# A change to a kernel

A Trainium2 kernel in raw Bass. Each change is traced through the code before it is run; then its result is given, and at the end why.

## The inputs

From the reference program:

~~~python
D_MODEL = 1024
BATCH = 1
SEQ = 256
DEPTH = 1
N_DIFF_HEADS = 8
DIFF_HEAD_DIM = 64
DIFF_V_DIM = 2 * DIFF_HEAD_DIM
DIFF_WIDTH = N_DIFF_HEADS * DIFF_V_DIM
POOL_WINDOWS = (2, 4, 8, 16)
N_POOL_GROUPS = len(POOL_WINDOWS)
POOL_GROUP_DIM = 128
POOL_WIDTH = N_POOL_GROUPS * POOL_GROUP_DIM
N_BRANCHES = 2
IN_COLS = 3 * DIFF_WIDTH + POOL_WIDTH + N_BRANCHES * D_MODEL
ROPE_THETA = 500000.0
ROT_DIM = DIFF_HEAD_DIM // 4
Q_BLOCK = 128
N_EXPERTS = 32
TOP_K = 4
D_FF_EXPERT = D_MODEL
SWIGLU_ALPHA = 1.702
SWIGLU_LIMIT = 7.0
NORM_EPS = 1e-6
SUBLN_EPS = 1e-5
N_MOD = 6
NEG_BIG = -1e30
kernel_name = "hybrid_diffattn_pool_moe_block"
_drawn_inputs = setup_inputs
def setup_inputs(seed: int = 0) -> dict:
    key = jax.random.key(seed)
    ks = jax.random.split(key, 26)
    L, D, E, F = DEPTH, D_MODEL, N_EXPERTS, D_FF_EXPERT
    def nrm(k, shape, s):
        return jax.random.normal(k, shape, jnp.float32) * s
    x = nrm(ks[0], (BATCH, SEQ, D), 1.0)
    c = nrm(ks[1], (BATCH, D), 1.0)
    positions = (jax.random.randint(ks[2], (BATCH, 1), 0, 1024) + jnp.arange(SEQ)[None, :]).astype(jnp.int32)
    return {
        "x": x,
        "c": c,
        "positions": positions,
        "w_ada": nrm(ks[3], (L, D, N_MOD * D), D ** -0.5),
        "b_ada": nrm(ks[4], (L, N_MOD * D), 0.01),
        "g_pre_mix": 1.0 + nrm(ks[5], (L, D), 0.05),
        "w_in": nrm(ks[6], (L, D, IN_COLS), D ** -0.5),
        "lambda_q1": nrm(ks[7], (L, DIFF_HEAD_DIM), 0.1),
        "lambda_k1": nrm(ks[8], (L, DIFF_HEAD_DIM), 0.1),
        "lambda_q2": nrm(ks[9], (L, DIFF_HEAD_DIM), 0.1),
        "lambda_k2": nrm(ks[10], (L, DIFF_HEAD_DIM), 0.1),
        "g_subln": 1.0 + nrm(ks[11], (L, DIFF_V_DIM), 0.05),
        "w_pool": nrm(ks[12], (L, N_POOL_GROUPS, POOL_GROUP_DIM, POOL_GROUP_DIM), POOL_GROUP_DIM ** -0.5),
        "pool_scale": 1.0 + nrm(ks[13], (L, POOL_WIDTH), 0.1),
        "w_proj_a": nrm(ks[14], (L, DIFF_WIDTH, D), DIFF_WIDTH ** -0.5),
        "w_proj_b": nrm(ks[15], (L, POOL_WIDTH, D), POOL_WIDTH ** -0.5),
        "w_out": nrm(ks[16], (L, D, D), D ** -0.5),
        "g_post_mix": 1.0 + nrm(ks[17], (L, D), 0.05),
        "g_pre_ffn": 1.0 + nrm(ks[18], (L, D), 0.05),
        "w_router": nrm(ks[19], (L, D, E), D ** -0.5),
        "b_router": nrm(ks[20], (L, E), 0.01),
        "w_exp1": nrm(ks[21], (L, E, D, 2 * F), D ** -0.5),
        "b_exp1": nrm(ks[22], (L, E, 2 * F), 0.01),
        "w_exp2": nrm(ks[23], (L, E, F, D), F ** -0.5),
        "b_exp2": nrm(ks[24], (L, E, D), 0.01),
        "g_post_ffn": 1.0 + nrm(ks[25], (L, D), 0.05),
    }
def setup_inputs(seed=0):
    import zlib
    import numpy as np
    out = dict(_drawn_inputs(seed))
    spreads = {}
    factors = {'lambda_k1': 64.832,
     'lambda_q2': 3.535,
     'lambda_k2': 12.501,
     'b_router': 3.191,
     'b_exp1': 8.0,
     'b_exp2': 8.0,
     'lambda_q1': 18.384}
    for name, (base, spread) in spreads.items():
        noise = np.random.default_rng([zlib.crc32(name.encode()), seed]).standard_normal(out[name].shape)
        drawn = base * np.exp(spread * noise) if base else spread * noise
        out[name] = __import__('jax').numpy.asarray(drawn.astype(out[name].dtype))
    for name, factor in factors.items():
        out[name] = (out[name] * factor).astype(out[name].dtype)
    return out
~~~

## The kernel

This version passes the check below. Parts that the changes do not touch are left out, as marked.

~~~python
from contextlib import ExitStack
import numpy as np
import concourse.bass as bass
from concourse import mybir
F32 = mybir.dt.float32
I32 = mybir.dt.int32
F32R = mybir.dt.float32r
BF16 = mybir.dt.bfloat16
ALU = mybir.AluOpType
ACT = mybir.ActivationFunctionType
AX = mybir.AxisListType
P = 128
D = 1024
T = 256
NT = T // P
KD = D // P
# ... lines 17 to 25 left out
E = 32
# ... lines 27 to 33 left out
LAM_INIT = 0.2
SCALE = DH ** -0.5
BIG = 1e30
IN_COLS = 3 * D + POOL_W + 2 * D
PI = float(np.float32(np.pi))
SLOTS = 128
MAX_ROUNDS = T // SLOTS
ITEMS = E + TOPK * T // SLOTS + 1
COLS = 512
NSLOT = 4
RAW_SLOTS = 3
SLOT = KD * COLS
C_IDENT = 0
C_MASK = C_IDENT + P
# ... lines 48 to 60 left out
def pool_bands():
    s, q = np.arange(T)[:, None], np.arange(T)[None, :]
# ... lines 63 to 65 left out
        for tt in range(NT):
# ... lines 67 to 77 left out
W1_CHUNKS = 4
W2_CHUNKS = 2
CH = W1_CHUNKS + W2_CHUNKS
KH = KD // 2
HALF_CHUNK = KH * COLS
HI_RING, LO_RING = 4, 3
HALVES = 2 * CH
PARTS = 3
# ... lines 86 to 100 left out
def turn_parts():
    rest, parts = 2 * np.pi, []
    for bits in (10, 10, 24):
        scale = 2.0 ** (bits - 1 - np.floor(np.log2(rest)))
# ... lines 105 to 108 left out
def block_kernel(nc, A, out):
    w_ada, w_in = A["w_ada"][0], A["w_in"][0]
    w1, w2 = A["w_exp1"][0], A["w_exp2"][0]
    with ExitStack() as ctx:
        def sb(name, shape, dt=F32):
            return ctx.enter_context(nc.sbuf_tensor(name, shape, dt))
        def sem(name):
            return ctx.enter_context(nc.semaphore(name))
        ring = sb("ring", [P, NSLOT, SLOT])
        x = sb("x", [P, NT, D])
        consts = sb("consts", [P, C_COLS])
        gt = sb("gt", [P, 2, D])
        ones = sb("ones", [P, P])
        st = sb("st", [P, 16])
        root = sb("root", [P, 3, NT * H])
        b1p = sb("b1p", [PARTS * E, 2 * FF], BF16)
        pick = sb("pick", [PARTS * E, E, P], BF16)
        pick1 = sb("pick1", [PARTS * E, E])
        ident_b = sb("ident_b", [P, P], BF16)
# ... lines 128 to 136 stand in the diff
        def pre(name, shape, dt=F32):
            return before.enter_context(nc.sbuf_tensor(name, shape, dt))
        with ExitStack() as before:
            hT = pre("hT", [P, KD, T])
            qk = pre("qk", [P, NT, 2 * D])
            qkT = pre("qkT", [P, 2 * H, T])
            v = pre("v", [P, NT, D])
            u = pre("u", [P, NT, POOL_W])
            gates = pre("gates", [P, NT, 2 * D])
# ... lines 146 to 152 left out
            pos_i = pre("pos_i", [P, NT], I32)
# ... lines 154 to 156 left out
            junk = pre("junk", [P, D])
# ... lines 158 to 161 left out
            sm = pre("sm", [P, 2, 2, T])
            out_ss = pre("out_ss", [P, 2 * NT])
            nbias = pre("nbias", [P, 2, 2])
            rsum = pre("rsum", [P, 2, 2])
            rinv = pre("rinv", [P, 2, 2])
            attT = pre("attT", [P, 2, NT, P])
# ... lines 168 to 185 stand in the diff
        xe_lo = sb("xe_lo", [P, KD, SLOTS], F32R)
        act_t = sb("act_t", [P, FF])
        aT_hi = sb("aT_hi", [P, FB, SLOTS], F32R)
        aT_lo = sb("aT_lo", [P, FB, SLOTS], F32R)
# ... lines 190 to 197 stand in the diff
        def bank(b):
            return ps[b - 4][:, :] if b >= 4 else ps_s[b // 2][:, b % 2, :]
        qk_flat = qk[:, :, :].rearrange("p a b -> p (a b)")
        xn = qk_flat[:, 0:NT * D].rearrange("p (a b) -> p a b", a=NT)
        o = xn
        mixed = xn
        mg = qk_flat[:, NT * D:2 * NT * D].rearrange("p (a b) -> p a b", a=NT)
# ... lines 205 to 207 left out
        squares = qkT_flat[:, 0:2 * NT * COLS].rearrange("p (a b) -> p a b", a=2 * NT)
        oT = qkT[:, 0:KD, :]
        g_flat = gates[:, :, :].rearrange("p a b -> p (a b)")
        dT = g_flat[:, 0:NG * T].rearrange("p (g t) -> p g t", g=NG)
        b1raw = v[:, :, :].rearrange("p a b -> p (a b)")[0:PARTS * E, :]
# ... lines 213 to 219 stand in the diff
        ident = consts[:, C_IDENT:C_IDENT + P]
        def raw_chunk(j):
            return ring[:, j % RAW_SLOTS, :]
        chunk_loaded = [sem(f"chunk{j}_loaded") for j in range(CH)]
# ... lines 224 to 246 left out
        b2_loaded = sem("b2_loaded")
# ... lines 248 to 279 left out
        h2_part1 = sem("h2_part1")
        h2_ready = sem("h2_ready")
        logits_done = sem("logits_done")
        mask_ready = sem("mask_ready")
        ex_ready = sem("ex_ready")
        comb_ready = sem("comb_ready")
        comb_turned = sem("comb_turned")
# ... lines 287 to 292 stand in the diff
        hi_ready = sem("hi_ready")
        lo_ready = sem("lo_ready")
        l1_used = sem("l1_used")
# ... lines 296 to 301 left out
        gathered = sem("gathered")
        xe_hi_ready = sem("xe_hi_ready")
        xe_lo_ready = sem("xe_lo_ready")
# ... lines 305 to 311 stand in the diff
        prel_ready = sem("prel_ready")
        y_ready = sem("y_ready")
        g_act_ready = sem("g_act_ready")
# ... lines 315 to 318 left out
        def _(sp):
            def source(kind, b):
                if kind == "ada":
                    return w_ada[:, b * COLS:(b + 1) * COLS].rearrange("(k p) n -> p k n", p=P)
                if kind == "in":
                    return w_in[:, b * COLS:(b + 1) * COLS].rearrange("(k p) n -> p k n", p=P)
                if kind == "pa":
                    return A["w_proj_a"][0][:, b * COLS:(b + 1) * COLS].rearrange("(k p) n -> p k n", p=P)
                if kind == "pb":
                    return A["w_proj_b"][0].rearrange("(k p) n -> p k n", p=P)
                return A["w_out"][0][:, b * COLS:(b + 1) * COLS].rearrange("(k p) n -> p k n", p=P)
            def wait_used(n):
                kind, b = CHUNKS[n]
                if kind == "ada" and b in ADA_COLS:
                    sp.wait_ge(mod_done, b + 1)
                elif kind == "in" and b < Z_EARLY:
                    sp.wait_ge(z_done, NT * (b + 1))
                elif (kind, b) in FILL_CHUNKS:
                    sp.wait_ge(fill_done, FILL_LAST[(kind, b)] + 1)
                elif kind == "pa":
                    sp.wait_ge(proj_a_done, NT * (b + 1))
                elif kind == "pb":
                    sp.wait_ge(proj_b_done, 2 * NT)
                else:
                    sp.wait_ge(out_done, NT + b + 1)
            def load_expert(e, j):
# ... lines 345 to 348 left out
                sp.dma_start(raw_chunk(j).rearrange("p (k n) -> p k n", n=COLS), src.rearrange("a (k p) n -> p (a k) n", p=P)).then_inc(chunk_loaded[j], 16)
# ... lines 350 to 357 left out
            ):
                sp.dma_start(dst, src).then_inc(rows_loaded, 16)
            def load(n):
# ... lines 361 to 365 left out
                sp.dma_start(dst, source(kind, b)).then_inc(slot_loaded[n % NSLOT], 16)
            load(0)
            for tt in range(NT):
                sp.dma_start(x[:, tt, :], A["x"][0, tt * P:(tt + 1) * P, :]).then_inc(x_loaded, 16)
# ... lines 370 to 373 left out
            for part in range(PARTS):
                sp.dma_start(b1raw[part * E:(part + 1) * E, :], A["b_exp1"][0]).then_inc(b1_loaded, 16)
            for dst, src in (
                (lams[:, 0, :], A["lambda_q1"].broadcast_to((P, DH))),
                (lams[:, 1, :], A["lambda_k1"].broadcast_to((P, DH))),
                (lams[:, 2, :], A["lambda_q2"].broadcast_to((P, DH))),
                (lams[:, 3, :], A["lambda_k2"].broadcast_to((P, DH))),
            ):
                sp.dma_start(dst, src).then_inc(head_loaded, 16)
            for dst, src in (
                (gt[:, 0, :], A["b_ada"][:, 2 * D:3 * D].broadcast_to((P, D))),
                (gt[:, 1, :], A["b_ada"][:, 5 * D:6 * D].broadcast_to((P, D))),
                (br[:, :], A["b_router"].broadcast_to((P, E))),
# ... lines 387 to 389 left out
            ):
                sp.dma_start(dst, src).then_inc(vec_loaded, 16)
            for n in range(6, NPRE):
                load(n)
            for j in range(CH):
                if j < RAW_SLOTS:
                    wait_used(NPRE - NSLOT + j)
                else:
# ... lines 398 to 404 stand in the diff
                    sp.wait_ge(lo_ready, n * HALVES + 2 * (CH + j - RAW_SLOTS + 1))
                    load_expert(e, j)
            for tt in range(NT):
                sp.wait_ge(y_ready, tt + 1)
                sp.dma_start(out[0, tt * P:(tt + 1) * P, :], y_sb[:, tt, :]).then_inc(stored, 16)
            sp.wait_ge(stored, 16 * NT)
        @block.tensor
        def _(pe):
# ... lines 413 to 416 left out
            def turn(src, done, group, b):
                for kk in range(2):
                    for tt in range(NT):
                        at = kk * T + tt * P
                        last = nc.tensor.transpose(bank(b)[:, at:at + P],
                                                   src[:, tt, (2 * group + kk) * P:(2 * group + kk + 1) * P], ident)
                last.then_inc(done, 1)
            def product(dst, lhs, rhs, k_tiles):
                for k in range(k_tiles):
                    last = nc.tensor.matmul(dst, lhs(k), rhs(k), start=(k == 0), stop=(k == k_tiles - 1))
                return last
# ... lines 428 to 430 left out
            nc.tensor.transpose(bank(0)[:, 0:R_ALL], rows[:, :], ident[0:R_ALL, 0:R_ALL]).then_inc(rows_turned, 1)
# ... lines 432 to 529 left out
            for i in range(2 * NT):
                half, tt = i // NT, i % NT
                product(bank(4 + i), lambda g: yT[:, g, tt * P:(tt + 1) * P],
                        lambda g: chunk(n, NG)[:, g, half * COLS:(half + 1) * COLS], NG).then_inc(proj_b_done, 1)
# ... lines 534 to 537 left out
            for i in range(2 * NT):
# ... lines 539 to 541 left out
                product(bank(i), lambda k: hT[:, k, tt * P:(tt + 1) * P], lambda k: chunk(m)[:, k, :],
# ... lines 543 to 546 left out
            for j in range(4):
                pe.wait_ge(h2T_ready, 2 * (j + 1))
                for tt in range(NT):
                    for kk in range(2):
                        k = 2 * j + kk
                        last = nc.tensor.transpose(bank(j)[:, (tt * 2 + kk) * P:(tt * 2 + kk + 1) * P],
                                                   hT[:, k, tt * P:(tt + 1) * P], ident)
                last.then_inc(h2_back, 1)
            for tt in range(NT):
                last = product(bank(4)[:, tt * E:(tt + 1) * E], lambda k: hT[:, k, tt * P:(tt + 1) * P],
                               lambda k: wr[:, k, :], KD)
            last.then_inc(logits_done, 1)
            pe.wait_ge(mask_ready, 1)
# ... lines 560 to 579 stand in the diff
                    k = half * KH + kk
                    for part in range(PARTS):
                        for tt in range(NT):
                            last = nc.tensor.matmul(bank(6 + half)[:, kk * SLOTS:(kk + 1) * SLOTS],
                                                    hp[:, part, tt, k * P:(k + 1) * P], onehot[:, tt, :],
                                                    start=(part == 0 and tt == 0), stop=(part == PARTS - 1 and tt == NT - 1))
                last.then_inc(gathered, 1)
            def chunk_product(j, n, hi, lo, e):
                dst = bank(4 + j % 2)[:, :]
                if j < W1_CHUNKS:
                    nc.tensor.matmul(dst, pick[:, bass.ds(e, 1), :].rearrange("p a t -> p (a t)"),
                                     b1p[:, j * COLS:(j + 1) * COLS], start=True, stop=False)
                for half in range(2):
                    unit = 2 * j + half
                    pe.wait_ge(lo_ready, n * HALVES + (unit + 1))
                    if half and j == W1_CHUNKS:
                        pe.wait_ge(aT_hi_ready, n * 2 + 2)
                        pe.wait_ge(aT_lo_ready, n * 2 + 2)
                    for kk in range(KH):
                        k = half * KH + kk
                        w_h = w_hi[:, unit % HI_RING, kk * COLS:(kk + 1) * COLS]
                        w_l = w_lo[:, unit % LO_RING, kk * COLS:(kk + 1) * COLS]
                        nc.tensor.matmul(dst, hi[:, k, :], w_h, start=(k == 0 and j >= W1_CHUNKS), stop=False)
                        nc.tensor.matmul(dst, hi[:, k, :], w_l, start=False, stop=False)
                        last = nc.tensor.matmul(dst, lo[:, k, :], w_h, start=False, stop=(k == KD - 1))
                    last.then_inc(half_done, 1)
            def turn_activations(j, n):
                pe.wait_ge(a_ready, n * W1_CHUNKS + (j + 1))
                for f in range(2 * j, 2 * j + 2):
                    last = nc.tensor.transpose(bank(6 + j // 2)[:, (f % 4) * SLOTS:(f % 4 + 1) * SLOTS],
                                               act_t[:, f * P:(f + 1) * P], ident)
                if j % 2:
                    last.then_inc(a_turned, 1)
# ... lines 613 to 643 stand in the diff
                        for part in range(PARTS):
                            for tt in range(NT):
                                last = nc.tensor.matmul(bank(7)[:, T:T + 1], onehot[:, tt, :], cp[:, tt, part, bass.ds(e, 1)],
                                                        start=(part == 0 and tt == 0),
                                                        stop=(part == PARTS - 1 and tt == NT - 1))
                        last.then_inc(sel_turned, 1)
                    if j >= 1:
                        if j == 3:
                            pe.wait_ge(sel_ready, n + 2)
                        turn_activations(j - 1, n)
                if ahead:
                    pe.wait_ge(aT_hi_ready, n * 2 + 1)
                    pe.wait_ge(aT_lo_ready, n * 2 + 1)
                    gather(n + 2, 0)
                turn_activations(3, n)
                for j in range(W1_CHUNKS, CH):
                    pe.wait_ge(l1_used, n * W1_CHUNKS + (j - 1))
                    if j == W1_CHUNKS:
                        pe.wait_ge(aT_hi_ready, n * 2 + 1)
                        pe.wait_ge(aT_lo_ready, n * 2 + 1)
                    chunk_product(j, n, aT_hi, aT_lo, e)
                    if ahead and j == W1_CHUNKS:
                        gather(n + 2, 1)
# ... lines 667 to 673 stand in the diff
        def _(act):
            def copy(dst, src):
                return nc.scalar.activation(dst, src, ACT.Copy)
# ... lines 677 to 680 left out
            for i in range(Z_EARLY * NT):
# ... lines 682 to 687 left out
                dst = (qk[:, tt, b * COLS:(b + 1) * COLS] if b < 4 else
                       v[:, tt, (b - 4) * COLS:(b - 3) * COLS] if b < 6 else u[:, tt, :])
                copy(dst, bank(i % 4)[:, :]).then_inc(z_copied, 1)
            for j in range(8):
                act.wait_ge(qk_turned, j + 1)
                copy(qkT[:, 2 * j:2 * j + 2, :], bank(4 + j % 4)[:, :]).then_inc(qkT_ready, 1)
            for r, gain in enumerate(("g_post_mix", "g_post_ffn")):
                act.dma_start(gpost[:, r, :], A[gain].broadcast_to((P, D))).then_inc(gpost_loaded, 16)
            for j in range(2):
                act.wait_ge(pool_done, j + 1)
                copy(dT[:, 2 * j:2 * j + 2, :], bank(j)[:, :]).then_inc(pool_copied, 1)
# ... lines 699 to 708 left out
            for i in range(UNITS + 2):
                if i < UNITS:
                    exponents(i)
                if i < FILL_ACT:
                    b, tt = FILLS[i][0][1] - Z_EARLY, FILLS[i][1]
                    act.wait_ge(fill_done, i + 1)
                    copy(gates[:, tt, b * COLS:(b + 1) * COLS], bank(6 + i % 2)[:, :]).then_inc(fill_act, 1)
                if 1 <= i <= UNITS:
# ... lines 717 to 721 left out
                    copy(attT[:, j % 2, 0:n, :], bank(4)[:, 0:n * P]).then_inc(attT_ready, 1)
                if i >= 2:
# ... lines 724 to 728 left out
                    copy(o[:, tt, h * DV:(h + 1) * DV], bank(5)[:, 0:DV]).then_inc(o_copied, 1)
            for tt in range(NT):
                nc.scalar.activation(gates[:, tt, :], gates[:, tt, :], ACT.Sigmoid).then_inc(gates_ready, 1)
            for j in range(4):
                act.wait_ge(o_turned, j + 1)
                nc.scalar.activation(oT[:, 2 * j:2 * j + 2, :], bank(4 + j)[:, :], ACT.Copy,
                                     scale=gsub[:, 0:1]).then_inc(oT_ready, 1)
            for j in range(4):
                act.wait_ge(m_turned, j + 1)
                copy(hT[:, 2 * j:2 * j + 2, :], bank(4 + j)[:, :]).then_inc(mT_ready, 1)
# ... lines 739 to 742 left out
            for j in range(4):
                act.wait_ge(h2_back, j + 1)
                copy(hp[:, 0, :, 2 * j * P:(2 * j + 2) * P], bank(j)[:, :].rearrange("p (t c) -> p t c", t=NT)
                     ).then_inc(h2_part1, 1)
            act.wait_ge(mg_ready, 2 * NT)
            act.dma_start(b2, A["b_exp2"][0]).then_inc(b2_loaded, 16)
            act.wait_ge(mask_ready, 1)
            for tt in range(NT):
# ... lines 751 to 759 stand in the diff
                    if j < CH:
                        act.wait_ge(chunk_loaded[j], n * 16 + 16)
# ... lines 762 to 778 stand in the diff
                    nc.scalar.activation(sg[:, :], zg[:, :], ACT.Sigmoid, scale=ALPHA).then_inc(sig_ready, 1)
                def weights(unit):
                    if ahead or unit < HALVES:
                        rounded_weights(unit, n)
                for j in range(CH):
                    if j == 3:
                        sigmoid(j)
                    weights(2 * j + 5)
                    if j < 3:
                        sigmoid(j)
                    if j == 1:
                        act.wait_ge(sel_turned, n + 1)
                        copy(wslot[:, :], bank(7)[:, T:T + 1])
                        copy(selT[:, :], bank(7)[:, 0:T]).then_inc(sel_ready, 1)
                        act.wait_ge(sel_ready, n + 2)
                    if j == 2:
                        act.wait_ge(a_turned, n * 2 + 1)
                        copy(aT_hi[:, 0:FB // 2, :], bank(6)[:, :]).then_inc(aT_hi_ready, 1)
                    if j == 3:
                        if ahead:
                            rounded_tokens(n * 2 + 3, 0)
                        act.wait_ge(a_turned, n * 2 + 2)
# ... lines 801 to 809 stand in the diff
            with act.Fori(0, last_item) as n:
                item(n, True)
            item(last_item, False)
            act.wait_ge(y_done, 1)
            for tt in range(NT):
                nc.scalar.activation(y_junk, ps_s[tt][:, :, :].rearrange("p a b -> p (a b)"), ACT.Square,
                                     accum_out=st[:, 6 + tt:7 + tt]).then_inc(y_squared, 1)
                act.wait_ge(y_squared, tt + 1)
        @block.vector
        def _(dve):
            steps = [0]
            def step(ins):
                steps[0] += 1
                ins.then_inc(dve_step, 1)
                dve.wait_ge(dve_step, steps[0])
# ... lines 825 to 851 left out
            for tt in range(NT):
                nc.vector.tensor_scalar(xn[:, tt, :], x[:, tt, :], st[:, tt:tt + 1], None, ALU.mult).then_inc(xn_ready, 1)
# ... lines 854 to 892 left out
            for tt in range(NT):
# ... lines 894 to 902 left out
                nc.vector.tensor_tensor(t2, rope_tmp[:, 2], rope_tmp[:, 3], ALU.add).then_inc(roped, 1)
# ... lines 904 to 918 left out
            def mask_scores(i):
# ... lines 920 to 925 left out
                nc.vector.tensor_tensor(sm[:, b, :, 0:n], ps_s[b][:, :, 0:n], causal, ALU.add).then_inc(scores_copied, 1)
# ... lines 927 to 929 left out
            def combine(i):
# ... lines 931 to 936 left out
                nc.vector.scalar_tensor_tensor(sm[:, b, 0, 0:n], sm[:, b, 0, 0:n], rinv[:, b, 0:1],
                                               sm[:, b, 1, 0:n], ALU.mult, ALU.add).then_inc(att_ready, 1)
# ... lines 939 to 976 left out
            for i in range(2 * NT):
# ... lines 978 to 981 left out
                part = mg[:, tt, half * COLS:(half + 1) * COLS]
                nc.vector.tensor_tensor(part, part, junk[:, 0:COLS], ALU.add).then_inc(mg_ready, 1)
# ... lines 984 to 998 left out
            step(nc.vector.memset(logit[:, :, E:E + 8], SENTINEL))
            step(nc.vector.memset(ones[:, :], 1.0))
            dve.wait_ge(logits_done, 1)
            step(nc.vector.tensor_tensor(logit[:, :, 0:E], bank(4)[:, 0:NT * E].rearrange("p (t e) -> p t e", t=NT),
                                         br[:, :].unsqueeze(1).broadcast_to((P, NT, E)), ALU.add))
            for tt in range(NT):
                step(nc.vector.max(top8[:, tt, :], logit[:, tt, :]))
            step(nc.vector.memset(top8[:, :, TOPK:8], SENTINEL))
            for tt in range(NT):
                step(nc.vector.match_replace(repl[:, tt, :], top8[:, tt, :], logit[:, tt, :], TAKEN))
            step(nc.vector.tensor_scalar(negtop[:, :], top8[:, :, 0], -1.0, None, ALU.mult))
            nc.vector.tensor_tensor(mask[:, :, :], repl[:, :, 0:E], logit[:, :, 0:E], ALU.not_equal
                                    ).then_inc(mask_ready, 1)
            dve.wait_ge(mask_ready, 1)
            dve.wait_ge(ex_ready, NT)
            step(nc.vector.tensor_tensor(ex[:, :, :], ex[:, :, :], mask[:, :, :], ALU.mult))
            step(nc.vector.tensor_reduce(wsum[:, :], ex[:, :, :], AX.X, ALU.add))
# ... lines 1016 to 1074 stand in the diff
                for tt in range(NT):
# ... lines 1076 to 1084 stand in the diff
                                        w_hi[:, unit % HI_RING, :].bitcast(F32), ALU.subtract).then_inc(lo_ready, 1)
            def rest_tokens(count, half):
                dve.wait_ge(xe_hi_ready, count)
# ... lines 1088 to 1094 stand in the diff
                rest_weights(unit, 0)
            def item(n, ahead):
                def link(ins):
# ... lines 1098 to 1104 stand in the diff
                    nc.vector.tensor_scalar(zg[:, :], z[:, 0:COLS:2], LIMIT, None, ALU.min).then_inc(gate_ready, 1)
                    nc.vector.tensor_scalar(zu[:, :], z[:, 1:COLS:2], LIMIT, -LIMIT, ALU.min, ALU.max
                                            ).then_inc(l1_used, 1)
                def activate(j):
                    dve.wait_ge(sig_ready, n * W1_CHUNKS + (j + 1))
                    dve.wait_ge(gate_ready, n * W1_CHUNKS + (j + 1))
                    dve.wait_ge(l1_used, n * W1_CHUNKS + (j + 1))
                    nc.vector.tensor_tensor(zg[:, :], zg[:, :], sg[:, :], ALU.mult).then_inc(g_act_ready, 1)
                    dve.wait_ge(g_act_ready, n * W1_CHUNKS + (j + 1))
                    nc.vector.scalar_tensor_tensor(act_t[:, j * 2 * P:(j + 1) * 2 * P], zu[:, :], 1.0, zg[:, :],
                                                   ALU.add, ALU.mult).then_inc(a_ready, 1)
                def rest_activations(half):
                    dve.wait_ge(aT_hi_ready, n * 2 + (half + 1))
# ... lines 1118 to 1123 stand in the diff
                for j in range(CH):
                    if j < 3:
                        clamp(j)
                        weights(2 * j + 4)
                        activate(j)
                        if j == 2:
                            rest_activations(0)
                            if ahead:
                                e = dve.value_load(item_e_i[0:1, bass.ds(n + 1, 1)], min_val=0, max_val=E - 1)
                                one_hot(e, n + 1, link)
                        weights(2 * j + 5)
                    elif j == 3:
                        clamp(j)
                        activate(j)
                        if ahead:
                            rest_tokens(n * 2 + 3, 0)
# ... lines 1140 to 1149 stand in the diff
            item(last_item, False)
            dve.wait_ge(y_squared, NT)
            inverse_rms(st[:, 6:6 + NT], D, EPS)
            for tt in range(NT):
                y = ps_s[tt][:, :, :].rearrange("p a b -> p (a b)")
                step(nc.vector.scalar_tensor_tensor(y_sb[:, tt, :], y, st[:, 6 + tt:7 + tt], gt[:, 1, :],
                                                    ALU.mult, ALU.mult))
                nc.vector.tensor_tensor(y_sb[:, tt, :], y_sb[:, tt, :], x[:, tt, :], ALU.add).then_inc(y_ready, 1)
        @block.gpsimd
        def _(pool):
            steps = [0]
            def step(ins):
                steps[0] += 1
                ins.then_inc(pool_step, 1)
                pool.wait_ge(pool_step, steps[0])
            pool.wait_ge(b1_loaded, 16 * PARTS)
            step(nc.gpsimd.tensor_copy(b1p[:, :], b1raw))
            for part in range(1, PARTS):
                own = slice(part * E, (part + 1) * E)
# ... lines 1169 to 1196 left out
~~~

## The check

Each version is built for the chip and then run in the instruction-level simulator with its race detector on. The run must end, and the outputs must be finite and agree with the reference within bounds. A version can fail by a data race, a semaphore race, a deadlock, NaN or inf, wrong values, a read of memory that it has not written, or a refusal by the build. The simulator fills memory that was never written with NaN and refuses most reads of bytes that still belong to an earlier tile. The race detector takes semaphore waits and drains, with what follows from them, as order. Queue order serves between TensorE's matmuls and transposes, except in the row-tile case below; on another engine it does not order a compute instruction's write after an earlier compute instruction's read, whatever the distance. It also counts as data races, when nothing orders them, two engines on one PSUM bank and 32-partition quadrant, reads included; two matmuls from different row tiles of one tiling mode into one bank and quadrant; and two Pool instructions in which different Q7 cores both read or both write the same 16 partitions, the cores being counted from each operand's start partition. A wait on an engine's compute instruction covers its earlier compute instructions. Most reads of SBUF or PSUM bytes last written under another tensor's name are refused, padding included.

## Change 1, to the kernel above

~~~diff
--- before.py
+++ after.py
@@ -128,9 +128,17 @@
         hp = sb("hp", [P, PARTS, NT, D], BF16)
         cp = sb("cp", [P, NT, PARTS, E], BF16)
         posm = sb("posm", [P, NT, E])
+        logit = sb("logit", [P, NT, E + 8])
+        mask = sb("mask", [P, NT, E])
+        ex = sb("ex", [P, NT, E])
+        comb = sb("comb", [P, NT, E])
+        combT = sb("combT", [E, T])
+        rounds = sb("rounds", [E, 1])
+        cum = sb("cum", [E, 1])
+        before_n = sb("before_n", [E, 2 * ITEMS + 1])
         item_base = sb("item_base", [P, ITEMS])
         item_e_i = sb("item_e_i", [P, ITEMS], I32)
-        last_i = sb("last_i", [P, E], I32)
+        last_i = sb("last_i", [P, 1], I32)
         pool_mark = sb("pool_mark", [P, 1])
         prel = sb("prel", [P, NT])
         onehot = sb("onehot", [P, NT, SLOTS], BF16)
@@ -168,18 +176,10 @@
             ss_h = pre("ss_h", [P, NT, H])
             wr = pre("wr", [P, KD, E])
             br = pre("br", [P, E])
-            logit = pre("logit", [P, NT, E + 8])
             top8 = pre("top8", [P, NT, 8])
             repl = pre("repl", [P, NT, E + 8])
-            mask = pre("mask", [P, NT, E])
-            ex = pre("ex", [P, NT, E])
             negtop = pre("negtop", [P, NT])
             wsum = pre("wsum", [P, NT])
-            comb = pre("comb", [P, NT, E])
-            combT = pre("combT", [E, T])
-            cum = pre("cum", [P, 2, E])
-            rounds = pre("rounds", [P, E])
-            item_e = pre("item_e", [P, ITEMS])
         w_hi = sb("w_hi", [P, HI_RING, HALF_CHUNK], F32R)
         w_lo = sb("w_lo", [P, LO_RING, HALF_CHUNK], F32R)
         xe_hi = sb("xe_hi", [P, KD, SLOTS], F32R)
@@ -190,8 +190,9 @@
         zg = sb("zg", [P, COLS // 2])
         zu = sb("zu", [P, COLS // 2])
         sg = sb("sg", [P, COLS // 2])
-        ye = sb("ye", [P, D])
-        selT = sb("selT", [P, T])
+        ye_hi = sb("ye_hi", [P, D], F32R)
+        ye_lo = sb("ye_lo", [P, D], F32R)
+        selT = sb("selT", [P, T], F32R)
         wslot = sb("wslot", [P, 1])
         ps = [ctx.enter_context(nc.psum_tensor(f"ps{b}", [P, COLS], F32)) for b in range(4)]
         ps_s = [ctx.enter_context(nc.psum_tensor(f"pss{b}", [P, 2, COLS], F32)) for b in range(2)]
@@ -213,7 +214,6 @@
         wpool = g_flat[:, 1536:2048].rearrange("p (g d) -> p g d", g=NG)
         bands = g_flat[:, 2048:4096].rearrange("p (a g t) -> p a g t", a=NT, g=NG)
         yT = u[:, :, :].rearrange("p a b -> p (a b)").rearrange("p (g t) -> p g t", g=NG)
-        le = hT[:, :, :].rearrange("p a b -> p (a b)")[:, 0:ITEMS * E].rearrange("p (n e) -> p n e", e=E)
         b2 = g_flat[0:E, 3072:4096]
         y_sb = ring[:, 0, 0:NT * D].rearrange("p (a b) -> p a b", a=NT)
         y_junk = ring[:, 1, 0:D]
@@ -287,6 +287,10 @@
         combT_ready = sem("combT_ready")
         places_done = sem("places_done")
         items_ready = sem("items_ready")
+        rounds_ready = sem("rounds_ready")
+        rounds_summed = sem("rounds_summed")
+        before_ready = sem("before_ready")
+        before_done = sem("before_done")
         tables_ready = sem("tables_ready")
         pool_step = sem("pool_step")
         half_done = sem("half_done")
@@ -305,7 +309,8 @@
         onehot_ready = sem("onehot_ready")
         sel_turned = sem("sel_turned")
         sel_ready = sem("sel_ready")
-        ye_ready = sem("ye_ready")
+        ye_hi_ready = sem("ye_hi_ready")
+        ye_lo_ready = sem("ye_lo_ready")
         y_done = sem("y_done")
         y_squared = sem("y_squared")
         dve_step = sem("dve_step")
@@ -398,7 +403,7 @@
                     sp.wait_ge(lo_ready, 2 * (j - RAW_SLOTS + 1))
                 load_expert(0, j)
             sp.wait_ge(items_ready, 1)
-            last_item = sp.value_load(last_i[0:1, E - 1:E], min_val=E - 1, max_val=ITEMS - 2)
+            last_item = sp.value_load(last_i[0:1, 0:1], min_val=E - 1, max_val=ITEMS - 2)
             with sp.Fori(0, last_item) as n:
                 e = sp.value_load(item_e_i[0:1, bass.ds(n + 1, 1)], min_val=0, max_val=E - 1)
                 for j in range(CH):
@@ -560,20 +565,14 @@
             tri = consts[:, C_TRI:C_TRI + P]
             product(bank(5)[:, 0:E], lambda s: tri, lambda s: mask[:, 0, :], 1)
             product(bank(5)[:, E:2 * E], lambda s: (ones[:, :], tri)[s], lambda s: mask[:, s, :], 2)
-            product(bank(5)[:, 2 * E:3 * E], lambda s: ones[:, :], lambda s: mask[:, s, :], 2).then_inc(places_done, 1)
-            pe.wait_ge(comb_ready, 1)
-            for tt in range(NT):
-                last = nc.tensor.transpose(bank(6)[0:E, tt * P:(tt + 1) * P], comb[:, tt, :], ident)
-            last.then_inc(comb_turned, 1)
-            pe.wait_ge(combT_ready, 1)
-            pe.wait_ge(b2_loaded, 16)
-            pe.wait_ge(h2_ready, 4)
-            for i in range(2 * NT):
-                tt, half = i // 2, i % 2
-                last = nc.tensor.matmul(bank(i)[:, :], combT[:, tt * P:(tt + 1) * P],
-                                        b2[:, half * COLS:(half + 1) * COLS], start=True, stop=False,
-                                        skip_group_check=True)
-            last.then_inc(half_done, LO_RING)
+            product(bank(5)[0:E, 2 * E:2 * E + 1], lambda s: mask[:, s, :], lambda s: ones[:, 0:1], NT
+                    ).then_inc(places_done, 1)
+            pe.wait_ge(rounds_ready, 1)
+            nc.tensor.matmul(bank(5)[0:E, 3 * E:3 * E + 1], tri[0:E, 0:E], rounds[:, :], start=True, stop=True
+                             ).then_inc(rounds_summed, 1)
+            pe.wait_ge(before_ready, 1)
+            nc.tensor.matmul(bank(5)[:, 4 * E:4 * E + 2 * ITEMS + 1], ones[0:E, :], before_n[:, :], start=True, stop=True
+                             ).then_inc(before_done, 1)
             def gather(count, half):
                 pe.wait_ge(onehot_ready, count)
                 for kk in range(KH):
@@ -613,31 +612,41 @@
             def scatter(last_one):
                 for i in range(2 * NT):
                     tt, half = i // 2, i % 2
-                    last = nc.tensor.matmul(bank(i)[:, :], selT[:, tt * P:(tt + 1) * P],
-                                            ye[:, half * COLS:(half + 1) * COLS], start=False, stop=last_one,
-                                            skip_group_check=True)
+                    for part in (ye_hi, ye_lo):
+                        last = nc.tensor.matmul(bank(i)[:, :], selT[:, tt * P:(tt + 1) * P],
+                                                part[:, half * COLS:(half + 1) * COLS], start=False,
+                                                stop=last_one and part is ye_lo, skip_group_check=True)
                 if last_one:
                     last.then_inc(y_done, 1)
+            pe.wait_ge(comb_ready, 1)
+            for tt in range(NT):
+                last = nc.tensor.transpose(bank(4)[0:E, tt * P:(tt + 1) * P], comb[:, tt, :], ident)
+            last.then_inc(comb_turned, 1)
+            for half in range(2):
+                gather(1, half)
+            pe.wait_ge(combT_ready, 1)
+            pe.wait_ge(b2_loaded, 16)
+            pe.wait_ge(h2_ready, 4)
+            for i in range(2 * NT):
+                tt, half = i // 2, i % 2
+                nc.tensor.matmul(bank(i)[:, :], combT[:, tt * P:(tt + 1) * P],
+                                 b2[:, half * COLS:(half + 1) * COLS], start=True, stop=False, skip_group_check=True)
             pe.wait_ge(items_ready, 1)
             pe.wait_ge(tables_ready, 1)
-            last_item = pe.value_load(last_i[0:1, E - 1:E], min_val=E - 1, max_val=ITEMS - 2)
-            for half in range(2):
-                gather(1, half)
+            last_item = pe.value_load(last_i[0:1, 0:1], min_val=E - 1, max_val=ITEMS - 2)
             def item(n, ahead):
                 e = pe.value_load(item_e_i[0:1, bass.ds(n, 1)], min_val=0, max_val=E - 1)
                 pe.wait_ge(xe_hi_ready, n * 2 + 2)
                 pe.wait_ge(xe_lo_ready, n * 2 + 2)
                 for j in range(W1_CHUNKS):
                     if j < 2:
-                        pe.wait_ge(ye_ready, n * 2 + (j + 1))
+                        pe.wait_ge(ye_lo_ready, n * 2 + (j + 1))
                     else:
                         pe.wait_ge(l1_used, n * W1_CHUNKS + (j - 1))
                     chunk_product(j, n, xe_hi, xe_lo, e)
-                    if j == 0:
-                        pe.wait_ge(ye_ready, n * 2 + 2)
+                    if j == 1:
                         pe.wait_ge(sel_ready, n + 1)
                         scatter(False)
-                    if j == 1:
                         for tt in range(NT):
                             nc.tensor.matmul(bank(7)[:, tt * P:(tt + 1) * P], onehot[:, tt, :], ident_b[:, :],
                                              start=True, stop=True)
@@ -667,7 +676,7 @@
             with pe.Fori(0, last_item) as n:
                 item(n, True)
             item(last_item, False)
-            pe.wait_ge(ye_ready, last_item * 2 + 4)
+            pe.wait_ge(ye_lo_ready, last_item * 2 + 4)
             pe.wait_ge(sel_ready, last_item + 2)
             scatter(True)
         @block.scalar
@@ -751,9 +760,7 @@
                 nc.scalar.activation(ex[:, tt, :], logit[:, tt, 0:E], ACT.Exp,
                                      bias=negtop[:, tt:tt + 1]).then_inc(ex_ready, 1)
             act.wait_ge(comb_turned, 1)
-            copy(combT[:, :], bank(6)[0:E, 0:T]).then_inc(combT_ready, 1)
-            act.wait_ge(items_ready, 1)
-            last_item = act.value_load(last_i[0:1, E - 1:E], min_val=E - 1, max_val=ITEMS - 2)
+            copy(combT[:, :], bank(4)[0:E, 0:T]).then_inc(combT_ready, 1)
             def rounded_weights(unit, n):
                 j, half = unit // 2, unit % 2
                 if half == 0:
@@ -762,17 +769,21 @@
                     else:
                         act.wait_ge(chunk_loaded[j - CH], n * 16 + 32)
                 if unit >= HI_RING:
-                    act.wait_ge(half_done, n * HALVES + (unit - HI_RING + 1 + LO_RING))
+                    act.wait_ge(half_done, n * HALVES + (unit - HI_RING + 1))
                 nc.scalar.activation(w_hi[:, unit % HI_RING, :],
                                      raw_chunk(j)[:, half * HALF_CHUNK:(half + 1) * HALF_CHUNK],
                                      ACT.Copy).then_inc(hi_ready, 1)
             def rounded_tokens(count, half):
                 act.wait_ge(gathered, count)
                 copy(xe_hi[:, half * KH:(half + 1) * KH, :], bank(6 + half)[:, :]).then_inc(xe_hi_ready, 1)
+            for unit in range(3):
+                rounded_weights(unit, 0)
             for half in range(2):
                 rounded_tokens(half + 1, half)
-            for unit in range(5):
+            for unit in range(3, 5):
                 rounded_weights(unit, 0)
+            act.wait_ge(items_ready, 1)
+            last_item = act.value_load(last_i[0:1, 0:1], min_val=E - 1, max_val=ITEMS - 2)
             def item(n, ahead):
                 def sigmoid(j):
                     act.wait_ge(gate_ready, n * W1_CHUNKS + (j + 1))
@@ -801,9 +812,9 @@
                         copy(aT_hi[:, FB // 2:FB, :], bank(7)[:, :]).then_inc(aT_hi_ready, 1)
                     if j >= W1_CHUNKS:
                         half = j - W1_CHUNKS
-                        act.wait_ge(half_done, n * HALVES + (2 * j + 2 + LO_RING))
-                        nc.scalar.activation(ye[:, half * COLS:(half + 1) * COLS], bank(4 + half)[:, :], ACT.Copy,
-                                             scale=wslot[:, 0:1]).then_inc(ye_ready, 1)
+                        act.wait_ge(half_done, n * HALVES + (2 * j + 2))
+                        nc.scalar.activation(ye_hi[:, half * COLS:(half + 1) * COLS], bank(4 + half)[:, :], ACT.Copy,
+                                             scale=wslot[:, 0:1]).then_inc(ye_hi_ready, 1)
                     if ahead and j == W1_CHUNKS:
                         rounded_tokens(n * 2 + 4, 1)
                     weights(2 * j + 6)
@@ -1016,59 +1027,22 @@
             step(nc.vector.reciprocal(wsum[:, :], wsum[:, :]))
             nc.vector.tensor_tensor(comb[:, :, :], ex[:, :, :], wsum[:, :].unsqueeze(2).broadcast_to((P, NT, E)), ALU.mult
                                     ).then_inc(comb_ready, 1)
-            def parts_of(rest, parts):
-                for i, part in enumerate(parts):
-                    step(nc.vector.tensor_copy(part, rest))
-                    if i < len(parts) - 1:
-                        step(nc.vector.tensor_tensor(rest, rest, part, ALU.subtract))
-            dve.wait_ge(comb_ready, 1)
-            step(nc.vector.tensor_copy(ex[:, :, :], comb[:, :, :]))
-            parts_of(ex[:, :, :], [cp[:, :, i, :] for i in range(PARTS)])
-            for j in range(4):
-                dve.wait_ge(h2_part1, j + 1)
-                cols = slice(2 * j * P, (2 * j + 2) * P)
-                rest = junk[:, 0:COLS].rearrange("p (t c) -> p t c", t=NT)
-                last = nc.vector.tensor_tensor(rest, bank(j)[:, :].rearrange("p (t c) -> p t c", t=NT),
-                                               hp[:, 0, :, cols], ALU.subtract)
-                last.then_inc(h2_ready, 1)
-                dve.wait_ge(h2_ready, j + 1)
-                parts_of(rest, [hp[:, i, :, cols] for i in range(1, PARTS)])
+            count = bank(5)[0:E, 2 * E:2 * E + 1]
             dve.wait_ge(places_done, 1)
+            nc.vector.tensor_scalar(rounds[:, :], count, float(SLOTS), 1.0, ALU.is_gt, ALU.add).then_inc(rounds_ready, 1)
             step(nc.vector.scalar_tensor_tensor(posm[:, :, :], bank(5)[:, 0:NT * E], 1.0,
                                                 mask[:, :, :].rearrange("p t e -> p (t e)"), ALU.add, ALU.mult))
             step(nc.vector.tensor_scalar(posm[:, :, :], posm[:, :, :], -1.0, None, ALU.add))
-            count = bank(5)[:, 2 * E:3 * E]
-            step(nc.vector.memset(rounds[:, :], 1.0))
-            for r in range(1, MAX_ROUNDS):
-                step(nc.vector.tensor_scalar(cum[:, 0, :], count, float(r * SLOTS), None, ALU.is_gt))
-                step(nc.vector.tensor_tensor(rounds[:, :], rounds[:, :], cum[:, 0, :], ALU.add))
-            step(nc.vector.tensor_copy(cum[:, 0, :], rounds[:, :]))
-            a, s = 0, 1
-            while s < E:
-                nc.vector.tensor_copy(cum[:, 1 - a, 0:s], cum[:, a, 0:s])
-                step(nc.vector.tensor_tensor(cum[:, 1 - a, s:E], cum[:, a, s:E], cum[:, a, 0:E - s], ALU.add))
-                a, s = 1 - a, 2 * s
-            step(nc.vector.tensor_scalar(last_i[:, :], cum[:, a, :], -1.0, None, ALU.add))
             items = consts[:, C_IOTA:C_IOTA + ITEMS]
-            step(nc.vector.tensor_tensor(le[:, :, :], cum[:, a, :].unsqueeze(1).broadcast_to((P, ITEMS, E)),
-                                         items.unsqueeze(2).broadcast_to((P, ITEMS, E)), ALU.is_le))
-            step(nc.vector.tensor_reduce(item_e[:, :], le[:, :, :], AX.X, ALU.add))
-            step(nc.vector.tensor_scalar(item_e[:, :], item_e[:, :], float(E - 1), None, ALU.min))
-            step(nc.vector.tensor_tensor(le[:, :, :], le[:, :, :], rounds[:, :].unsqueeze(1).broadcast_to((P, ITEMS, E)),
-                                         ALU.mult))
-            step(nc.vector.tensor_reduce(item_base[:, :], le[:, :, :], AX.X, ALU.add))
-            step(nc.vector.tensor_tensor(item_base[:, :], items, item_base[:, :], ALU.subtract))
-            step(nc.vector.tensor_scalar(item_base[:, :], item_base[:, :], float(SLOTS), None, ALU.mult))
-            step(nc.vector.tensor_copy(item_e_i[:, :], item_e[:, :]))
-            dve.wait_ge(half_done, LO_RING)
-            step(nc.vector.memset(ye[:, :], 0.0))
-            step(nc.vector.memset(selT[:, :], 0.0))
-            nc.vector.memset(prel[:, :], 0.0).then_inc(ye_ready, 2)
-            nc.vector.memset(zg[:, :], 0.0).then_inc(sel_ready, 1)
-            dve.wait_ge(ye_ready, 2)
-            dve.wait_ge(sel_ready, 1)
-            nc.vector.memset(st[:, 14:16], 0.0).then_inc(items_ready, 1)
-            last_item = dve.value_load(last_i[0:1, E - 1:E], min_val=E - 1, max_val=ITEMS - 2)
+            dve.wait_ge(rounds_ready, 1)
+            dve.wait_ge(rounds_summed, 1)
+            step(nc.vector.tensor_tensor(cum[:, :], bank(5)[0:E, 3 * E:3 * E + 1], rounds[:, :], ALU.add))
+            nc.vector.tensor_scalar(before_n[:, 0:ITEMS], items[0:E, :], cum[:, 0:1], None, ALU.is_ge)
+            nc.vector.tensor_scalar(before_n[:, ITEMS:2 * ITEMS], items[0:E, :], cum[:, 0:1], rounds[:, 0:1],
+                                    ALU.is_ge, ALU.mult)
+            nc.vector.tensor_copy(before_n[:, 2 * ITEMS:], rounds[:, :]).then_inc(before_ready, 1)
+            dve.wait_ge(before_ready, 1)
+            step(nc.vector.memset(item_base[:, 0:1], 0.0))
             def one_hot(e, n, then):
                 then(nc.vector.tensor_scalar(prel[:, :], posm[:, :, bass.ds(e, 1)],
                                              item_base[:, bass.ds(n, 1)], None, ALU.subtract))
@@ -1076,9 +1050,40 @@
                     last = nc.vector.tensor_scalar(onehot[:, tt, :], consts[:, C_IOTA:C_IOTA + SLOTS],
                                                    prel[:, tt:tt + 1], None, ALU.is_equal)
                 last.then_inc(onehot_ready, 1)
+            def item_tables():
+                dve.wait_ge(before_done, 1)
+                table = bank(5)[:, 4 * E:4 * E + 2 * ITEMS + 1]
+                step(nc.vector.tensor_scalar(item_e_i[:, :], table[:, 0:ITEMS], float(E - 1), None, ALU.min))
+                step(nc.vector.tensor_scalar(last_i[:, :], table[:, 2 * ITEMS:], -1.0, None, ALU.add))
+                step(nc.vector.tensor_tensor(item_base[:, :], items, table[:, ITEMS:2 * ITEMS], ALU.subtract))
+                nc.vector.tensor_scalar(item_base[:, :], item_base[:, :], float(SLOTS), None, ALU.mult
+                                        ).then_inc(items_ready, 1)
+                dve.wait_ge(items_ready, 1)
+            h2_bank = lambda j: bank(j)[:, :].rearrange("p (t c) -> p t c", t=NT)
+            for j in range(4):
+                dve.wait_ge(h2_part1, j + 1)
+                cols = slice(2 * j * P, (2 * j + 2) * P)
+                rest = junk[:, (j % 2) * COLS:(j % 2 + 1) * COLS].rearrange("p (t c) -> p t c", t=NT)
+                nc.vector.tensor_tensor(rest, h2_bank(j), hp[:, 0, :, cols], ALU.subtract).then_inc(h2_ready, 1)
+                dve.wait_ge(h2_ready, j + 1)
+                step(nc.vector.tensor_copy(hp[:, 1, :, cols], rest))
+                step(nc.vector.tensor_tensor(hp[:, 2, :, cols], rest, hp[:, 1, :, cols], ALU.subtract))
+            one_hot(0, 0, step)
+            item_tables()
+            step(nc.vector.tensor_copy(cp[:, :, 0, :], comb[:, :, :]))
+            step(nc.vector.tensor_tensor(ex[:, :, :], comb[:, :, :], cp[:, :, 0, :], ALU.subtract))
+            step(nc.vector.tensor_copy(cp[:, :, 1, :], ex[:, :, :]))
+            step(nc.vector.tensor_tensor(cp[:, :, 2, :], ex[:, :, :], cp[:, :, 1, :], ALU.subtract))
+            nc.vector.memset(ye_hi[:, :].bitcast(F32), 0.0)
+            nc.vector.memset(ye_lo[:, :].bitcast(F32), 0.0).then_inc(ye_lo_ready, 2)
+            nc.vector.memset(selT[:, :].bitcast(F32), 0.0).then_inc(sel_ready, 1)
+            dve.wait_ge(ye_lo_ready, 2)
+            dve.wait_ge(sel_ready, 1)
+            last_item = dve.value_load(last_i[0:1, 0:1], min_val=E - 1, max_val=ITEMS - 2)
             def rest_weights(unit, n):
                 j, half = unit // 2, unit % 2
-                dve.wait_ge(half_done, n * HALVES + (unit + 1))
+                if unit >= LO_RING:
+                    dve.wait_ge(half_done, n * HALVES + (unit - LO_RING + 1))
                 dve.wait_ge(hi_ready, n * HALVES + (unit + 1))
                 nc.vector.tensor_tensor(w_lo[:, unit % LO_RING, :],
                                         raw_chunk(j)[:, half * HALF_CHUNK:(half + 1) * HALF_CHUNK],
@@ -1088,7 +1093,6 @@
                 nc.vector.tensor_tensor(xe_lo[:, half * KH:(half + 1) * KH, :], bank(6 + half)[:, :],
                                         xe_hi[:, half * KH:(half + 1) * KH, :].bitcast(F32), ALU.subtract
                                         ).then_inc(xe_lo_ready, 1)
-            one_hot(0, 0, step)
             for half in range(2):
                 rest_tokens(half + 1, half)
             for unit in range(4):
@@ -1098,7 +1102,7 @@
                     ins.then_inc(prel_ready, 1)
                     dve.wait_ge(prel_ready, n + 1)
                 def clamp(j):
-                    dve.wait_ge(half_done, n * HALVES + (2 * j + 2 + LO_RING))
+                    dve.wait_ge(half_done, n * HALVES + (2 * j + 2))
                     if j:
                         dve.wait_ge(a_ready, n * W1_CHUNKS + j)
                     z = bank(4 + j % 2)[:, :]
@@ -1118,6 +1122,12 @@
                     blocks = slice(half * FB // 2, (half + 1) * FB // 2)
                     nc.vector.tensor_tensor(aT_lo[:, blocks, :], bank(6 + half)[:, :], aT_hi[:, blocks, :].bitcast(F32),
                                             ALU.subtract).then_inc(aT_lo_ready, 1)
+                def rest_results(half):
+                    dve.wait_ge(ye_hi_ready, n * 2 + (half + 1))
+                    own = slice(half * COLS, (half + 1) * COLS)
+                    nc.vector.scalar_tensor_tensor(ye_lo[:, own], bank(4 + half)[:, :], wslot[:, 0:1],
+                                                   ye_hi[:, own].bitcast(F32), ALU.mult, ALU.subtract
+                                                   ).then_inc(ye_lo_ready, 1)
                 def weights(unit):
                     if ahead or unit < HALVES:
                         rest_weights(unit, n)
@@ -1140,10 +1150,15 @@
                         rest_activations(1)
                         weights(2 * j + 4)
                         weights(2 * j + 5)
+                    elif j == W1_CHUNKS:
+                        weights(2 * j + 4)
+                        if ahead:
+                            rest_tokens(n * 2 + 4, 1)
+                        weights(2 * j + 5)
                     else:
+                        rest_results(0)
                         weights(2 * j + 4)
-                        if ahead and j == W1_CHUNKS:
-                            rest_tokens(n * 2 + 4, 1)
+                        rest_results(1)
                         weights(2 * j + 5)
             with dve.Fori(0, last_item) as n:
                 item(n, True)
~~~

### Trace

1. Diff in order.
 - `logit`, `mask`, `ex`, `comb`, `combT`, `rounds`, `cum` become lasting tensors. `before_n` [32, 83] is new (ITEMS = 32 + 8 + 1 = 41). `last_i` shrinks to one column, and `le` and `item_e` go.
 - `ye` becomes `ye_hi`/`ye_lo` in F32R, and `selT` becomes F32R.
 - New semaphores: `rounds_ready`, `rounds_summed`, `before_ready`, `before_done`, `ye_hi_ready`, `ye_lo_ready`.
 - PE: the count goes to bank 5 column 64, the cumulative rounds to column 96, the tables to columns 128..210. The comb transposes move to bank 4. The first gathers move before the b2 products, the extra `half_done` of 3 goes, and scatter moves to j == 1 in two parts.
 - ACT: the combT copy reads bank 4, weights 0..2 are rounded before `items_ready`, and the `half_done` offsets drop LO_RING.
 - DVE: the item tables are derived from PSUM, `one_hot(0, 0)` runs early, `rest_results` is new, and the `half_done` waits lose 3.

2. Space. Lasting growth is 320+256·3+1024+4+4+332 = 2452 bytes, less 124 for `last_i`; the later group gains 4096. The total needs `C_COLS` and other lines left out, so it cannot be formed. The visible large items (ring 65536, w_hi 32768, w_lo 24576, hp 12288 and the rest) reach roughly 202,000 bytes with the growth, against about 212,992 usable. No overflow is shown.

3. New PE operands. `mask[:, s, :]` as stationary gives 32 output rows, and `ones[:, 0:1]` moves one column. `tri[0:E, 0:E]` with `rounds` contracts 32 partitions. `ones[0:E, :]` with `before_n` gives 128 rows by 83 columns, ending at column 211 of 512. All are fp32 and inside one bank. The scatter has F32R on both sides. These are legal shapes.

4. Bank 5 sequence, followed by hand. PE issues three products; the last does `.then_inc(places_done, 1)`. DVE waits `places_done` 1 and issues `tensor_scalar(rounds[:, :], count, ...).then_inc(rounds_ready, 1)`, which reads bank 5 on partitions 0..31. Without a further wait it issues `scalar_tensor_tensor(posm[:, :, :], bank(5)[:, 0:NT * E], ...)`, which reads bank 5 on all four quadrants.

5. Meanwhile PE stands at `pe.wait_ge(rounds_ready, 1)` and then writes `bank(5)[0:E, 3 * E:3 * E + 1]`, quadrant 0 of the same bank. Does anything order that write against the `posm` read? The increment PE waits for belongs to the instruction before the `posm` read. A wait on an engine's compute instruction covers that instruction and its earlier compute instructions, not later ones.

6. Does an order run the other way? DVE waits `rounds_summed` only after the `posm` step, just before `cum`. That puts `cum` after the matmul, not the `posm` read before it. PE waits for no `dve_step`. So the pair is unordered both ways. Could the different columns (0..63 against 96) save it? The Trainium skill's PSUM page states that a TensorE write and a VectorE read on one bank and quadrant collide even at disjoint columns. Bank 5 is `ps[1]` for both, and quadrant 0 is shared. This is a data race.

7. Next, `before_done`. PE waits `before_ready`, incremented on the last of three DVE writes after `cum` was stepped, so the `posm` and `cum` reads of bank 5 are finished. `item_tables` waits `before_done`. Ordered.

8. `one_hot(0, 0, step)` reads `item_base[:, 0:1]`, set by a stepped memset. `prel` is stepped, so the later write of `item_base` in `item_tables` follows that read. The one value read early is 0, right for item 0.

9. Bank 4 transposes. The DVE read of the logits there was stepped before `comb_ready`, on which PE waits. ACT reads after `comb_turned`. The first chunk product writing bank 4 needs `xe_hi_ready` 2, which ACT gives after the combT copy. Closed.

10. Early `w_hi` writes over the released buffers. By the listed order `w_hi` covers `hT`, `qk` and part of `qkT`. The last PE read of `hT` is the logits product, before `comb_turned`. b2 lies at bytes 65536..69632, under `act_t`, written only in item 0 after chunk products that PE issues after b2's; `half_done` orders it.

11. Start-up counts. ACT units 0..3 need no `half_done`; unit 4 needs 4 - 4 + 1 = 1. DVE units 0..2 need none; unit 3 needs 1. PE's first half needs `lo_ready` 1, `xe_lo_ready` 2, `ye_lo_ready` 1 and `items_ready`. DVE issues tokens, then unit 0, so PE gets its first increment without circular waiting.

12. Middle and last items. `rest_results` reads bank 4+half after `ye_hi_ready` n·2+half+1, hence after ACT's read. Chunk 0 of item n waits `ye_lo_ready` n·2+1 and chunk 1 waits n·2+2, covering those bank reads. `wslot` is rewritten after `sel_turned`, which follows chunk 1 and so both reads by DVE. The final scatter waits `last_item * 2 + 4`, two from the memset plus two per item. Counts agree.

13. Weighing. The bank 5 overlap between the `posm` read and the rounds matmul is unordered on every schedule, comes before the item loop, and depends on no data. No build fault, cycle or unwritten read appears in the printed lines. The forecast is a PSUM bank race reported by the detector.

Verdict before the run: it fails with a data race (chance of passing: 4 in 100).

### Result

The version failed with a data race.

~~~text
PsumBankConflict: PSUM bank conflict (core 0): PE WRITE(ps1) and the earlier DVE READ(ps1) both use PSUM bank 1, partitions 0-31, and nothing orders them: the earlier instruction is DVE instruction #370 and engine PE is only synchronized with DVE instructions through #369.
Prior Instruction I-2885 : DVE TensorScalarPtr out=[dt.float32@posm_set:[[64, 128], [1, 64]]] in=[dt.float32@ps1_set:[[512, 128], [1, 64]], 1, dt.float32@mask_set:[[64, 128], [1, 64]]] op0=AluOpType.add reverse0=False op1=AluOpType.mult reverse1=False apply_transpose=False is_tensor_scalar_addr=False is_scalar_tensor_tensor=True is_tensor_tensor_scan=False negate_second_output=False  update:S[dve_step]++1
Current Instruction I-991 :  PE Matmult wait:S[rounds_ready]>=1 out=[dt.float32@ps1_set+96:[[512, 32], [1, 1]]] in=[dt.float32@rounds_set:[[1, 32], [1, 1]], dt.float32@consts_set+384:[[648, 32], [1, 32]]] start_tensor_calc=True stop_tensor_calc=True tile_size=(32, 32) tile_position=(0, 0)  update:S[rounds_summed]++1
~~~

## Trying a fix

Steps 5 and 6 found it: DVE #370 is the `posm` read of `ps1`, columns 0 to 63. PE's write at `ps1_set+96` waits for `rounds_ready`, which #369 raises. The `posm` read must precede that increment; swapping the two instructions supplies this.

~~~diff
--- before.py
+++ after.py
@@ -1030,7 +1030,7 @@
             count = bank(5)[0:E, 2 * E:2 * E + 1]
             dve.wait_ge(places_done, 1)
-            nc.vector.tensor_scalar(rounds[:, :], count, float(SLOTS), 1.0, ALU.is_gt, ALU.add).then_inc(rounds_ready, 1)
             step(nc.vector.scalar_tensor_tensor(posm[:, :, :], bank(5)[:, 0:NT * E], 1.0,
                                                 mask[:, :, :].rearrange("p t e -> p (t e)"), ALU.add, ALU.mult))
+            nc.vector.tensor_scalar(rounds[:, :], count, float(SLOTS), 1.0, ALU.is_gt, ALU.add).then_inc(rounds_ready, 1)
             step(nc.vector.tensor_scalar(posm[:, :, :], posm[:, :, :], -1.0, None, ALU.add))
             items = consts[:, C_IOTA:C_IOTA + ITEMS]
~~~

Both bank 5 reads now come no later than the instruction that raises `rounds_ready`, so PE's wait covers them. The `posm` step needs only `places_done` and `mask`, both already there, and no count changes, so no cycle arises. The later `tensor_scalar` on `posm` touches no PSUM. What remains is a second fault hidden behind the first, most likely an early write into released space whose left-out readers cannot be checked, or the new two-part results. Chance of passing: 80 in 100.

The patched version passed the check.

The run confirms that putting the `posm` read before the `rounds` instruction removes the bank 5 race, and no second fault shows; no chip ran the patched version. It cures the fault and keeps the whole change. It gives up the overlap of PE's rounds matmul with the `posm` read, the very overlap that was illegal. Letting PE wait for a count raised by the `posm` read would also serve.

## Why change 1 failed

The rule that decides the case is from the Trainium skill's PSUM page: TensorE and VectorE may not be on one bank and quadrant at once, disjoint columns included.

Before the change the early `rounds_ready` handshake did not exist. PE's next write to bank 5 after the `places_done` products was a chunk product of the first item. It waited for `items_ready`, which DVE raised only after its stepped reads of bank 5.

On a chip a simultaneous write and read there raises `PSUM_COLLISION` and can return wrong data. Whether the two overlap in a given execute was not run.

The trace in hindsight. The forecast was right, and by the right cause: steps 4 to 6 found the pair before the run, including the useless direction of the `rounds_summed` wait. Recounted, these hold: 2452 bytes of lasting growth less 124, b2 at 65536..69632 under `act_t`, 83 table columns from 128, and `last_item * 2 + 4`. Step 2's rough total of 202,000 counts only printed tensors and cannot settle the space by itself; the build and the pass of the patched version, which keeps those tensors, settle that it fits. The same pass shows that the orders closed in steps 7 to 12 raise no complaint in the simulator.

To carry over. When TensorE is to write a PSUM bank and quadrant after VectorE or ScalarE has read or written there, even in other columns, check that TensorE's wait covers the last of those accesses. The increment must come from that access or from something ordered after it, not from an earlier one.
